# A change to a kernel

A Trainium2 kernel in Tile. Each change is traced through the code before it is run; then its result is given, and at the end why.

## The reference

~~~python
import jax, jax.numpy as jnp
from jax import lax
import numpy as np
D_MODEL = 1024
BATCH = 1
SEQ = 1024
DEPTH = 1
GRID_W = 64
CTX_LEN = 256
D_MIX = D_MODEL
D_ATTN = D_MIX // 2
D_CONV = D_MIX - D_ATTN
HEAD_DIM = 64
N_HEADS = D_ATTN // HEAD_DIM
WIN_H = 8
WIN_W = 16
CONV_K = 3
ROPE_THETA = 10000.0
RMS_EPS = 1e-6
SPLIT_POINTS = (D_ATTN, 2 * D_ATTN, 3 * D_ATTN, 4 * D_ATTN,
                4 * D_ATTN + D_CONV, 4 * D_ATTN + 2 * D_CONV, 4 * D_ATTN + 3 * D_CONV)
D_IN = 4 * D_ATTN + 4 * D_CONV
kernel_name = "hybrid_natten_shortconv_dit_block"
def rmsnorm(x, g):
    xf = x.astype(jnp.float32)
    y = xf * lax.rsqrt(jnp.mean(xf * xf, axis=-1, keepdims=True) + RMS_EPS)
    return (y * g.astype(jnp.float32)).astype(x.dtype)
def adaln(cond, w_ada, b_ada):
    m = jax.nn.silu(cond) @ w_ada + b_ada
    return jnp.split(m, 3, axis=-1)
def heads(t):
    return t.reshape(*t.shape[:-1], N_HEADS, HEAD_DIM)
def axial_rope(t, n_cols):
    S = t.shape[1]
    nf = HEAD_DIM // 4
    inv = ROPE_THETA ** (-jnp.arange(nf, dtype=jnp.float32) / nf)
    pos = jnp.arange(S, dtype=jnp.int32)
    row = (pos // n_cols).astype(jnp.float32)
    col = (pos % n_cols).astype(jnp.float32)
    ang = jnp.stack([row[:, None] * inv, col[:, None] * inv], axis=1)
    cos = jnp.cos(ang)[:, None, :, None, :]
    sin = jnp.sin(ang)[:, None, :, None, :]
    tf = t.astype(jnp.float32).reshape(*t.shape[:-1], 2, 2, nf)
    rot = jnp.stack([-tf[..., 1, :], tf[..., 0, :]], axis=-2)
    return (tf * cos + rot * sin).reshape(t.shape).astype(t.dtype)
def neighbourhood_attention(q, k, v, kc, vc, rpb):
    Bn, S, H, Dh = q.shape
    rows = S // GRID_W
    wh = min(WIN_H, rows)
    scale = Dh ** -0.5
    q_plain = q.reshape(Bn, rows, GRID_W, H, Dh)
    q_rot = axial_rope(q, GRID_W).reshape(Bn, rows, GRID_W, H, Dh)
    k_rot = axial_rope(k, GRID_W).reshape(Bn, rows, GRID_W, H, Dh)
    v_g = v.reshape(Bn, rows, GRID_W, H, Dh)
    qi = jnp.arange(rows)
    row_start = jnp.clip(qi - wh // 2, 0, rows - wh)
    row_idx = row_start[:, None] + jnp.arange(wh)[None, :]
    k_rows = k_rot[:, row_idx]
    v_rows = v_g[:, row_idx]
    cols = jnp.arange(GRID_W)
    col_start = jnp.clip(cols - WIN_W // 2, 0, GRID_W - WIN_W)
    col_valid = (cols[None, :] >= col_start[:, None]) & (cols[None, :] < col_start[:, None] + WIN_W)
    dr = row_idx - qi[:, None] + (WIN_H - 1)
    dc = jnp.clip(cols[None, :] - cols[:, None] + (WIN_W - 1), 0, 2 * WIN_W - 2)
    bias = rpb[:, dr[:, None, :, None], dc[None, :, None, :]].astype(jnp.float32)
    s_lat = jnp.einsum('biqhd,birkhd->bhiqrk', q_rot, k_rows,
                       preferred_element_type=jnp.float32) * scale + bias
    s_lat = jnp.where(col_valid[:, None, :], s_lat, -jnp.inf)
    s_ctx = jnp.einsum('biqhd,blhd->bhiql', q_plain, kc,
                       preferred_element_type=jnp.float32) * scale
    n_lat = wh * GRID_W
    s = jnp.concatenate([s_lat.reshape(*s_lat.shape[:4], n_lat), s_ctx], axis=-1)
    p = jax.nn.softmax(s, axis=-1).astype(v.dtype)
    p_lat = p[..., :n_lat].reshape(s_lat.shape)
    p_ctx = p[..., n_lat:]
    o = (jnp.einsum('bhiqrk,birkhd->biqhd', p_lat, v_rows)
         + jnp.einsum('bhiql,blhd->biqhd', p_ctx, vc))
    return o.reshape(Bn, S, H * Dh)
def context_attention(qc, kc, vc):
    Bn, L, H, Dh = qc.shape
    s = jnp.einsum('blhd,bmhd->bhlm', qc, kc, preferred_element_type=jnp.float32) * (Dh ** -0.5)
    p = jax.nn.softmax(s, axis=-1).astype(vc.dtype)
    return jnp.einsum('bhlm,bmhd->blhd', p, vc).reshape(Bn, L, H * Dh)
def centred_short_conv(u, w, b):
    L = u.shape[1]
    pad = CONV_K // 2
    up = jnp.pad(u, ((0, 0), (pad, pad), (0, 0)))
    y = b
    for i in range(CONV_K):
        y = y + up[:, i:i + L] * w[i]
    return y
def gated_short_conv(u, bg, cg, zc, conv_w, conv_b):
    return bg * centred_short_conv(cg * u, conv_w, conv_b) * jax.nn.silu(zc)
def hybrid_layer(x, ctx, c, c_ctx, w_ada, b_ada, norm_g, w_in, q_norm_g, k_norm_g,
                 rpb, conv_w, conv_b, w_out, update_ctx):
    shift, scale, gate = adaln(c, w_ada, b_ada)
    shift_c, scale_c, gate_c = adaln(c_ctx, w_ada, b_ada)
    h = rmsnorm(x, norm_g) * (1 + scale[:, None]) + shift[:, None]
    hc = rmsnorm(ctx, norm_g) * (1 + scale_c) + shift_c
    q, k, v, za, u, bg, cg, zc = jnp.split(h @ w_in, SPLIT_POINTS, axis=-1)
    q = rmsnorm(heads(q), q_norm_g)
    k = rmsnorm(heads(k), k_norm_g)
    if update_ctx:
        qc, kc, vc, zac, uc, bgc, cgc, zcc = jnp.split(hc @ w_in, SPLIT_POINTS, axis=-1)
    else:
        kc, vc = jnp.split(hc @ w_in[:, D_ATTN:3 * D_ATTN], 2, axis=-1)
    kc = rmsnorm(heads(kc), k_norm_g)
    vc = heads(vc)
    attn = neighbourhood_attention(q, k, heads(v), kc, vc, rpb) * jax.nn.silu(za)
    conv = gated_short_conv(u, bg, cg, zc, conv_w, conv_b)
    x_new = x + gate[:, None] * (jnp.concatenate([attn, conv], axis=-1) @ w_out)
    if update_ctx:
        qc = rmsnorm(heads(qc), q_norm_g)
        attn_c = context_attention(qc, kc, vc) * jax.nn.silu(zac)
        conv_c = gated_short_conv(uc, bgc, cgc, zcc, conv_w, conv_b)
        ctx_new = ctx + gate_c * (jnp.concatenate([attn_c, conv_c], axis=-1) @ w_out)
    else:
        ctx_new = ctx
    return x_new, ctx_new
def setup_inputs(seed: int = 0) -> dict:
    key = jax.random.key(seed)
    ks = jax.random.split(key, 14)
    f32 = jnp.float32
    x = jax.random.normal(ks[0], (BATCH, SEQ, D_MODEL), f32)
    c = jax.random.normal(ks[1], (BATCH, D_MODEL), f32)
    ctx = jax.random.normal(ks[2], (BATCH, CTX_LEN, D_MODEL), f32)
    c_ctx = jax.random.normal(ks[3], (D_MODEL,), f32)
    w_ada = jax.random.normal(ks[4], (DEPTH, D_MODEL, 3 * D_MODEL), f32) * (0.5 * D_MODEL ** -0.5)
    b_ada = jax.random.normal(ks[5], (DEPTH, 3 * D_MODEL), f32) * 0.01
    norm_g = 1.0 + 0.1 * jax.random.normal(ks[6], (DEPTH, D_MODEL), f32)
    w_in = jax.random.normal(ks[7], (DEPTH, D_MODEL, D_IN), f32) * D_MODEL ** -0.5
    q_norm_g = 1.0 + 0.1 * jax.random.normal(ks[8], (DEPTH, HEAD_DIM), f32)
    k_norm_g = 1.0 + 0.1 * jax.random.normal(ks[9], (DEPTH, HEAD_DIM), f32)
    rpb = 0.1 * jax.random.normal(ks[10], (DEPTH, N_HEADS, 2 * WIN_H - 1, 2 * WIN_W - 1), f32)
    conv_w = jax.random.normal(ks[11], (DEPTH, CONV_K, D_CONV), f32) * CONV_K ** -0.5
    conv_b = 0.01 * jax.random.normal(ks[12], (DEPTH, D_CONV), f32)
    w_out = jax.random.normal(ks[13], (DEPTH, D_MIX, D_MODEL), f32) * D_MIX ** -0.5
    return {"x": x, "c": c, "ctx": ctx, "c_ctx": c_ctx, "w_ada": w_ada, "b_ada": b_ada,
            "norm_g": norm_g, "w_in": w_in, "q_norm_g": q_norm_g, "k_norm_g": k_norm_g,
            "rpb": rpb, "conv_w": conv_w, "conv_b": conv_b, "w_out": w_out}
def reference(x, c, ctx, c_ctx, w_ada, b_ada, norm_g, w_in, q_norm_g, k_norm_g,
              rpb, conv_w, conv_b, w_out):
    for l in range(DEPTH):
        x, ctx = hybrid_layer(x, ctx, c, c_ctx, w_ada[l], b_ada[l], norm_g[l], w_in[l],
                              q_norm_g[l], k_norm_g[l], rpb[l], conv_w[l], conv_b[l], w_out[l],
                              update_ctx=(l < DEPTH - 1))
    return x
_drawn_inputs = setup_inputs
def setup_inputs(seed=0):
    import zlib
    import numpy as np
    out = dict(_drawn_inputs(seed))
    spreads = {}
    factors = {'ctx': 6.223,
     'b_ada': 7.052,
     'q_norm_g': 8.0,
     'k_norm_g': 8.0,
     'rpb': 50.423,
     'conv_b': 36.693}
    for name, (base, spread) in spreads.items():
        noise = np.random.default_rng([zlib.crc32(name.encode()), seed]).standard_normal(out[name].shape)
        drawn = base * np.exp(spread * noise) if base else spread * noise
        out[name] = __import__('jax').numpy.asarray(drawn.astype(out[name].dtype))
    for name, factor in factors.items():
        out[name] = (out[name] * factor).astype(out[name].dtype)
    return out
~~~

## The kernel

This version passes the check below. Parts that the changes do not touch are left out, as marked.

~~~python
from contextlib import ExitStack
import numpy as np
import concourse.bacc as bacc
import concourse.bass as bass
import concourse.tile as tile
from concourse import bass_isa, mybir
from concourse.bass_utils import run_bass_kernel_spmd
F32 = mybir.dt.float32
F32R = mybir.dt.float32r
BF16 = mybir.dt.bfloat16
AF = mybir.ActivationFunctionType
ALU = mybir.AluOpType
# ... lines 13 to 15 left out
P = 128
D = 1024
T = 1024
L = 256
KT = D // P
GW, GH = 64, 16
NB = 8
NH, HD = 8, 64
# ... lines 24 to 27 left out
def body(tc, es, x, c, ctxt, c_ctx, w_ada, b_ada, norm_g, w_in, q_g, k_g, rpbr, conv_w, conv_b,
         w_out, cst, out):
    nc = tc.nc
    pe, act, dve, pool, sp = nc.tensor, nc.scalar, nc.vector, nc.gpsimd, nc.sync
    def sbuf(name, side=None, bufs=1):
        kw = {} if side is None else {"side": side}
# ... lines 34 to 36 left out
    def mm3(ps, ah, al, bh, bl, first, last):
        pe.matmul(ps, ah, bh, start=first, stop=False)
        pe.matmul(ps, ah, bl, start=False, stop=False)
        pe.matmul(ps, al, bh, start=False, stop=last)
    dr = es.enter_context(tc.tile_pool(name="dr", bufs=1, space=DRAM))
    hc_d = dr.tile([KT, P, 2 * L], F32, name="hc_d")
    t2_d = dr.tile([8, NH * 31, 24], F32, name="t2_d")
    t3_d = dr.tile([NH, 16, 8, 384], F32, name="t3_d")
    o_d = dr.tile([NPAIR, P, T], F32, name="o_d")
    t_d = dr.tile([4, P, T], F32, name="t_d")
    z_d = dr.tile([KT, P, T], F32, name="z_d")
    g_d = dr.tile([1, D], F32, name="g_d")
    rs_d = dr.tile([NH, 2, 512], F32, name="rs_d")
    ri_d = dr.tile([NH, 2, 512], F32, name="ri_d")
    cp = es.enter_context(sbuf("cp"))
    cs = cp.tile([P, cst.shape[1] - P - 2], F32, name="cs")
    ci = cp.tile([P, P + 2], F32, name="ci")
    sp.dma_start(ci, cst[:, 0:P + 2])
    ident, comb = ci[:, 0:P], ci[0:4, P:P + 2]
    o = 0
    cos_t = cs[:, o:o + 512].rearrange("p (b d) -> p b d", b=NB); o += 512
    sin_t = cs[:, o:o + 512].rearrange("p (b d) -> p b d", b=NB); o += 512
# ... lines 59 to 61 left out
    rows = [(c[0], 8), (c_ctx, 8), (norm_g[0], 8), (b_ada[0, 0:2048], 16),
            (conv_w[0], 12), (conv_b[0], 4)]
    r = 0
    for src, n in rows:
        if len(src.shape) == 2:
            sp.dma_start(vec[r:r + n], src.rearrange("t (a p) -> (t a) p", p=P))
        else:
            sp.dma_start(vec[r:r + n], src.rearrange("(a p) -> a p", p=P))
# ... lines 70 to 82 left out
    hs = ExitStack()
    hpool = hs.enter_context(sbuf("hpool", side="right"))
    hh = [hpool.tile([P, T], F32R, name=f"hh{k}") for k in range(KT)]
    hl = [hpool.tile([P, T], F32R, name=f"hl{k}") for k in range(KT)]
    class Pair:
        pass
    def load_chunk(pp, col, k, bufs=8):
        raw = pp.tile([P, 3, P], F32, name="wr", tag="wr", bufs=2)
        sp.dma_start(raw, bass.AP(w_in.tensor, w_in.offset + (k * P) * 4096 + col,
                                  [[4096, P], [512, 3], [1, P]]))
        raw = raw[:].rearrange("p a b -> p (a b)")
        wh = pp.tile([P, 384], F32R, name="wh", tag="wh", bufs=bufs)
        wl = pp.tile([P, 384], F32R, name="wl", tag="wl", bufs=bufs)
        act.copy(wh, raw)
        dve.tensor_tensor(wl, raw, wh[:].bitcast(F32), ALU.subtract)
        return wh, wl
    def head_rms(pp, ps, qn, n):
        sq = pp.tile([P, 256], F32, name="sq", tag="sq", bufs=2)
        act.activation(sq[:, :n * HD], ps[:, :n * HD], AF.Square)
        ss = pp.tile([P, 4], F32, name="ss", tag="ss", bufs=3)
        dve.tensor_reduce(ss[:, :n], sq[:, :n * HD].rearrange("p (h d) -> p h d", d=HD), AX.X, ALU.add)
        pool.tensor_scalar(ss[:, :n], ss[:, :n], 1.0 / HD, EPS, ALU.mult, ALU.add)
        pool.tensor_tensor(ss[:, :n], ss[:, :n], mhalf[:, :n], ALU.pow)
        for h in range(n):
            dve.scalar_tensor_tensor(qn[:, h * HD:(h + 1) * HD], ps[:, h * HD:(h + 1) * HD],
                                     ss[:, h:h + 1], gqk[:, 1 if n == 2 else h // 2],
                                     ALU.mult, ALU.mult)
    def put_v(vh, vl, ps):
        src = ps.rearrange("p (s d) -> p s d", s=2)
        v2 = vh.rearrange("p (a d) -> p a d", d=HD)[:, 0:3:2]
        l2 = vl.rearrange("p (a d) -> p a d", d=HD)[:, 0:3:2]
        act.copy(v2, src)
        dve.tensor_tensor(l2, src, v2.bitcast(F32), ALU.subtract)
    def put_k(kt, kl, ps, at, n):
        a, b = slice(0, 64), slice(64, P)
        cols = slice(at, at + n)
        act.copy(kt[a, 0, cols], ps[a])
        act.copy(kt[b, 1, cols], ps[b])
        dve.tensor_tensor(kl[a, cols], ps[a], kt[a, 0, cols].bitcast(F32), ALU.subtract)
        dve.tensor_tensor(kl[b, cols], ps[b], kt[b, 1, cols].bitcast(F32), ALU.subtract)
# ... lines 123 to 132 stand in the diff
        dve.tensor_tensor(rot[:].rearrange("p (h d) -> p h d", h=4),
                          qn[:].rearrange("p (h d) -> p h d", h=4),
                          cos_t[:, t:t + 1].broadcast_to([P, 4, HD]), ALU.mult)
        for f in range(2):
            sn = sin_t[:, t].rearrange("p (o a f i) -> p o a f i", o=1, a=2, f=2)[:, :, :, f]
            pool.tensor_tensor(t4[:, :, :, f], q4[:, :, :, 1 - f],
                               sn.broadcast_to([P, 4, 2, 16]), ALU.mult)
        dve.tensor_tensor(rot, rot, tmp, ALU.add)
        return qn, rot
    def put_qk(psT, tag, pr, two, t0):
        pA = psT.tile([P, 2, 2, P], F32, name="trA", tag=tag, bufs=2)
        pB = psT.tile([P, 512], F32, name="trB", tag=tag, bufs=2)
        for i, (qn, rot) in enumerate(two):
            pe.transpose(pA[:, 0, i], rot[:, 0:P], ident)
            pe.transpose(pA[:, 1, i], qn[:, 0:P], ident)
            pe.transpose(pB[:, i * P:(i + 1) * P], rot[:, P:256], ident)
        a, b = slice(0, 64), slice(64, P)
        cols = slice(t0 * P, (t0 + 2) * P)
        src = pA[:].rearrange("p k i d -> p k (i d)")
        act.copy(pr.q[a, :, 0, cols], src[a])
        act.copy(pr.q[b, :, 1, cols], src[b])
        dve.tensor_tensor(pr.q[b, :, 0, cols], src[a], pr.q[a, :, 0, cols].bitcast(F32), ALU.subtract)
        dve.tensor_tensor(pr.q[a, :, 1, cols], src[b], pr.q[b, :, 1, cols].bitcast(F32), ALU.subtract)
        put_k(pr.k, pr.kl, pB[:, :256], t0 * P, 256)
    def ctx_part(pp, psT, pr, ch):
        acc = [psT.tile([P, 512], F32, name="cacc", tag="S", bufs=2) for _ in range(2)]
        for k in range(KT):
            hcs = pp.tile([P, 2, L], F32R, name="hcs", tag="hcs", bufs=3)
            sp.dma_start(hcs[:].bitcast(F32), hc_d[k].rearrange("p (a t) -> p a t", a=2))
            wh, wl = ch[k]
            for i in range(2):
                mm3(acc[i][:, :256], hcs[:, 0, i * P:(i + 1) * P], hcs[:, 1, i * P:(i + 1) * P],
# ... lines 165 to 171 stand in the diff
        put_k(pr.kc, pr.klc, pB[:, :256], 0, 256)
    def proj_tile(psT, ch, t, ks=range(KT), ps=None):
        if ps is None:
            ps = psT.tile([P, 512], F32, name="pacc", tag="SO"[t % 2], bufs=2)
        for k in ks:
            wh, wl = ch[k]
            mm3(ps[:, :384], hh[k][:, t * P:(t + 1) * P], hl[k][:, t * P:(t + 1) * P],
                wh, wl, k == 0, k == KT - 1)
        return ps
    def unit(col):
        raw = uw.tile([P, KT, P], F32, name="uraw", tag="uraw", bufs=1)
        sp.dma_start(raw, w_in[0, :, col:col + P].rearrange("(k p) n -> p k n", p=P))
        wh = uw.tile([P, KT, P], F32R, name="uh", tag="uh", bufs=2)
        wl = uw.tile([P, KT, P], F32R, name="ul", tag="ul", bufs=2)
        act.copy(wh, raw)
        dve.tensor_tensor(wl, raw, wh[:].bitcast(F32), ALU.subtract)
        for half in range(2):
            ps = psm.tile([P, 512], F32, name="pu", tag="U", bufs=2)
            cols = slice(half * 512, (half + 1) * 512)
            for k in range(KT):
                mm3(ps, wh[:, k], wl[:, k], hh[k][:, cols], hl[k][:, cols], k == 0, k == KT - 1)
            yield half, ps
    def blocked(v):
        return v.rearrange("p (b r c) -> p b r c", b=4, r=16)
    def natural(v, half):
        return v.rearrange("p (r b c) -> p b r c", r=16, b=8)[:, 4 * half:4 * half + 4]
    def z_col(f):
        return CZA + f * P if f < 4 else CZC + (f - 4) * P
    def spill_z(f):
        for half, ps in unit(z_col(f)):
            zb = cvp.tile([P, 512], F32, name="zb", tag="ub", bufs=2)
            act.copy(zb, ps)
            sp.dma_start(z_d[f, :, half * 512:(half + 1) * 512], zb)
    def conv_group(i, done=None):
        def halves_of(col):
            return enumerate(done[col]) if done else unit(col + i * P)
        cu = cvp.tile([P, T + 2], F32, name="cu", tag="cu", bufs=1)
        pool.memset(cu[:, 0:1], 0.0)
        pool.memset(cu[:, T + 1:T + 2], 0.0)
        ub = {}
        for half, ps in halves_of(CU):
            ub[half] = cvp.tile([P, 512], F32, name="ub", tag="ub", bufs=2)
            act.copy(ub[half], ps)
        for half, ps in halves_of(CCG):
            dve.tensor_tensor(natural(cu[:, 1:T + 1], half), blocked(ps), blocked(ub[half][:]), ALU.mult)
        cv = cvp.tile([P, T], F32, name="cv", tag="cv", bufs=1)
        pool.tensor_scalar(cv, cu[:, 1:T + 1], cw[:, 4 + i:5 + i], cb[:, i:i + 1], ALU.mult, ALU.add)
        dve.scalar_tensor_tensor(cv, cu[:, 0:T], cw[:, i:i + 1], cv, ALU.mult, ALU.add)
        dve.scalar_tensor_tensor(cv, cu[:, 2:T + 2], cw[:, 8 + i:9 + i], cv, ALU.mult, ALU.add)
        for half, ps in halves_of(CBG):
            tb = cvp.tile([P, 512], F32, name="tb", tag="ub", bufs=2)
            dve.tensor_tensor(blocked(tb[:]), blocked(ps), natural(cv[:], half), ALU.mult)
            sp.dma_start(t_d[i, :, half * 512:(half + 1) * 512], tb)
    uw = es.enter_context(sbuf("uw"))
    cvs = ExitStack()
    cvp = cvs.enter_context(sbuf("cvp"))
    xs = ExitStack()
# ... lines 229 to 231 left out
    xp = xs.enter_context(sbuf("xp", side="right"))
    pst = ExitStack()
    ps0 = pst.enter_context(psum("ps0"))
    pv = ps0.tile([P, 512], F32, name="pv", tag="tr", bufs=8)
    pe.transpose(pv[:, :nvec], vec[:nvec], ident[:nvec, :nvec])
    dve.tensor_copy(vecT, pv[:, :nvec])
    act.activation(c2[:].rearrange("p a k -> p (a k)"), vecT[:, 0:16], AF.Silu)
    dve.tensor_scalar(b1, bsc, 1.0, None, ALU.add)
    c4 = cp.tile([P, KT, 4], F32R, name="c4")
    c4h = c4[:, :, 0:2].rearrange("p k a -> p a k")
    act.copy(c4h, c2)
    dve.tensor_tensor(c4[:, :, 2:4].rearrange("p k a -> p a k"), c2, c4h.bitcast(F32), ALU.subtract)
    def load_slab(k):
        parts = []
        for j in range(2):
            s = sl.tile([P, KT, P], F32, name="slab", tag="slab", bufs=3)
            sp.dma_start(s, bass.AP(w_ada.tensor, w_ada.offset + j * 1024 + k * P,
                                    [[3072, P], [3072 * P, KT], [1, P]]))
            parts.append(s)
        return parts
    def slab_mm(k, parts):
        sh = sl.tile([P, KT, 2, P], F32R, name="slabh", tag="slabh", bufs=1)
        so = sl.tile([P, KT, 2, P], F32R, name="slabl", tag="slabl", bufs=1)
        pr_ = ps0.tile([P, 512], F32, name="pr", tag="tr", bufs=8)
        for j in range(2):
            act.copy(sh[:, :, j], parts[j])
            dve.tensor_tensor(so[:, :, j], parts[j], sh[:, :, j].bitcast(F32), ALU.subtract)
# ... lines 259 to 263 left out
        act.copy(rw, pr_[:4, :256])
        pm = ps0.tile([P, 512], F32, name="pm", tag="tr", bufs=8)
        for j in range(2):
            pe.matmul(pm[:, 2 * j:2 * j + 2], rw[:, j * P:(j + 1) * P], comb,
                      start=(j == 0), stop=(j == 1), skip_group_check=True)
        abk = ab[:, k].rearrange("p (w j) -> p j w", w=2)
        dve.tensor_scalar(abk[:, 0], pm[:, 0:2], bsh[:, k:k + 1], None, ALU.add)
        dve.tensor_scalar(abk[:, 1], pm[:, 2:4], b1[:, k:k + 1], ng[:, k:k + 1], ALU.add, ALU.mult)
    def rms(xtile, n_name):
        sqj = xp.tile([P, D], BF16, name="sqj", tag="sqj", bufs=1)
        ss = xp.tile([P, 1], F32, name="xss", tag="xss", bufs=4)
        act.activation(sqj, xtile, AF.Square, accum_out=ss)
        pool.tensor_scalar(ss, ss, 1.0 / D, EPS, ALU.mult, ALU.add)
        pool.tensor_tensor(ss, ss, mhalf[:, 0:1], ALU.pow)
        dve.tensor_scalar(xtile, xtile, ss, None, ALU.mult)
    slabs = {0: load_slab(0)}
    xT = [xt.tile([P, T], F32, name=f"xT{k}") for k in range(KT)]
    slab_mm(0, slabs[0])
    for g in range(4):
        two = []
        for i in range(2):
            t = 2 * g + i
            xx = xp.tile([P, D], F32, name="xx", tag="xx", bufs=4)
            sp.dma_start(xx, x[0, t * P:(t + 1) * P])
            rms(xx, t)
            two.append(xx)
        for k2 in range(KT // 2):
            pt = ps0.tile([P, 2, 256], F32, name="pt", tag="tr", bufs=8)
            for kk in range(2):
                for i in range(2):
                    k = 2 * k2 + kk
                    pe.transpose(pt[:, kk, i * P:(i + 1) * P], two[i][:, k * P:(k + 1) * P], ident)
            for kk in range(2):
                k = 2 * k2 + kk
                src = pt[:, kk].rearrange("p (r b c) -> p r b c", r=4, b=8)
                dst = xT[k][:].rearrange("p (b r c) -> p r b c", b=8, r=16)[:, 4 * g:4 * g + 4]
                if kk == 0:
                    act.copy(dst, src)
                else:
                    dve.tensor_copy(dst, src)
    sp.dma_start(cs, cst[:, P + 2:])
    gqk = cp.tile([P, 2, HD], F32, name="gqk")
    sp.dma_start(gqk[:, 0], q_g.broadcast_to([P, HD]))
    sp.dma_start(gqk[:, 1], k_g.broadcast_to([P, HD]))
    dve.tensor_scalar(gqk[:, 0], gqk[:, 0], 0.125, None, ALU.mult)
    acc0 = [[ps0.tile([P, 512], F32, name=f"acc{u}{i}", tag="tr", bufs=8) for i in range(2)] for u in range(3)]
    xcs = []
    for k in range(KT):
        if k + 1 < KT:
            slabs[k + 1] = load_slab(k + 1)
        wh, wl = load_chunk(pp0, CU, k, 3)
        dve.tensor_scalar(xT[k], xT[k], ab[:, k, 1:2], ab[:, k, 0:1], ALU.mult, ALU.add)
        act.copy(hh[k], xT[k])
        dve.tensor_tensor(hl[k], xT[k], hh[k][:].bitcast(F32), ALU.subtract)
        if k + 1 < KT:
            slab_mm(k + 1, slabs[k + 1])
        for u in range(3):
            for half in range(2):
                uc, cols = slice(u * P, (u + 1) * P), slice(half * 512, (half + 1) * 512)
                mm3(acc0[u][half], wh[:, uc], wl[:, uc], hh[k][:, cols], hl[k][:, cols], k == 0, k == KT - 1)
    for i in range(2):
        xx = xp.tile([P, D], F32, name="xx", tag="xx", bufs=4)
        sp.dma_start(xx, ctxt[0, i * P:(i + 1) * P])
        rms(xx, 8 + i)
        xcs.append(xx)
    for k2 in range(KT // 2):
        pt = ps0.tile([P, 2, 256], F32, name="pt", tag="tr", bufs=8)
        for kk in range(2):
            k = 2 * k2 + kk
            for i in range(2):
                pe.transpose(pt[:, kk, i * P:(i + 1) * P], xcs[i][:, k * P:(k + 1) * P], ident)
        for kk in range(2):
            k = 2 * k2 + kk
            hcw = xp.tile([P, L], F32, name="hcw", tag="hcw", bufs=2)
            hcs = xp.tile([P, 2, L], F32, name="hco", tag="hco", bufs=2)
            hch = xp.tile([P, L], F32R, name="hch", tag="hch", bufs=2)
            act.activation(hcw, pt[:, kk], AF.Identity, bias=ab[:, k, 2:3], scale=ab[:, k, 3:4])
            act.copy(hch, hcw)
            hcl = xp.tile([P, L], F32R, name="hcl", tag="hcl", bufs=2)
            dve.tensor_tensor(hcl, hcw, hch[:].bitcast(F32), ALU.subtract)
            sp.dma_start(hc_d[k, :, 0:L], hch[:].bitcast(F32))
            sp.dma_start(hc_d[k, :, L:2 * L], hcl[:].bitcast(F32))
    conv_group(0, {u: acc0[n] for n, u in enumerate((CU, CBG, CCG))})
    xs.close()
    pst.close()
    psm = es.enter_context(psum("psm"))
    prs = ExitStack()
    prp = prs.enter_context(sbuf("prp", side="right"))
    pr = Pair()
    pr.q = prp.tile([P, 2, 2, T], F32R, name="q_s")
    pr.k = prp.tile([P, 2, T], F32R, name="k_s")
    pr.kl = prp.tile([P, T], F32R, name="k_l")
    pr.vh = prp.tile([P, NB, 192], F32R, name="v_h")
    pr.vl = prp.tile([P, NB, 192], F32R, name="v_l")
    pr.kc = prp.tile([P, 2, L], F32R, name="kc_s")
    pr.klc = prp.tile([P, L], F32R, name="kc_l")
    pr.vch = prp.tile([P, 2, 192], F32R, name="vc_h")
    pr.vcl = prp.tile([P, 2, 192], F32R, name="vc_l")
    for v, val in ((pr.vh, 1.0), (pr.vl, 0.0), (pr.vch, 1.0), (pr.vcl, 0.0)):
        pool.memset(v[:, :, 64:128].bitcast(F32), val)
    for kc in range(8):
        sp.dma_start(t2_d[kc], bass.AP(rpbr.tensor, rpbr.offset + 7 - kc, [[31, NH * 31], [1, 24]]))
    t2 = t2_d[:]
    for kr in range(16):
# ... lines 368 to 502 stand in the diff
    def gate_part():
        gacc = cvp.tile([P, D], F32, name="gacc", tag="cv", bufs=1)
        pool.memset(gacc, 0.0)
        sp.dma_start(gacc[0:1], b_ada[0:1, 2 * D:3 * D])
        for q in range(8):
            gs = uw.tile([P, KT, P], F32, name="gs", tag="uraw", bufs=1)
            sp.dma_start(gs, bass.AP(w_ada.tensor, w_ada.offset + 2 * D + q * P,
                                     [[3072, P], [3072 * P, KT], [1, P]]))
            ga = gacc[:, q * P:(q + 1) * P]
            for kt in range(KT):
                dve.scalar_tensor_tensor(ga, gs[:, kt], c2[:, 0, kt:kt + 1], ga, ALU.mult, ALU.add)
        for nh in range(2):
            ps = psm.tile([P, 512], F32, name="pgate", tag="U", bufs=2)
            pe.matmul(ps, ones, gacc[:, nh * 512:(nh + 1) * 512], start=True, stop=True)
            gr = cvp.tile([P, 512], F32, name="gr", tag="ub", bufs=2)
            act.copy(gr[0:1], ps[0:1])
            sp.dma_start(g_d[:, nh * 512:(nh + 1) * 512], gr[0:1])
    direct = (1, 2, 3)
    for i in range(4):
        if i:
            conv_group(i)
        spill_z(4 + i)
    gate_part()
    spill_z(0)
    cvs.close()
    op = es.enter_context(sbuf("op"))
    yh = [op.tile([P, T], F32R, name=f"yh{f}") for f in range(KT)]
    yl = [op.tile([P, T], F32R, name=f"yl{f}") for f in range(KT)]
    def load_wo(wp, nh, f):
        raw = op.tile([P, 512], F32, name="woraw", tag="woraw", bufs=2)
        sp.dma_start(raw, w_out[0, f * P:(f + 1) * P, nh * 512:(nh + 1) * 512])
        wh = wp.tile([P, 512], F32R, name=f"woh{f}")
        wl = wp.tile([P, 512], F32R, name=f"wol{f}")
        act.copy(wh, raw)
        dve.tensor_tensor(wl, raw, wh[:].bitcast(F32), ALU.subtract)
        return wh, wl
    gate = op.tile([P, D], F32, name="gate")
    sp.dma_start(gate, g_d.broadcast_to([P, D]))
    forder = [4, 5, 6, 7, 0, 1, 2, 3]
    def gated(f, half, z):
        cols = slice(half * 512, (half + 1) * 512)
        zs = op.tile([P, 512], F32, name="zs", tag="zs", bufs=2)
        tb = op.tile([P, 512], F32, name="zt", tag="zt", bufs=2)
        sp.dma_start(tb, (o_d[f] if f < 4 else t_d[f - 4])[:, cols])
        if z is None:
            sp.dma_start(zs, z_d[f, :, cols])
            z = zs
        act.activation(zs, z, AF.Silu)
        dve.tensor_tensor(tb, tb, zs, ALU.mult)
        act.copy(natural(yh[f][:], half), blocked(tb[:]))
        dve.tensor_tensor(natural(yl[f][:], half), blocked(tb[:]),
                          natural(yh[f][:].bitcast(F32), half), ALU.subtract)
# ... lines 555 to 561 left out
    wp0 = es.enter_context(sbuf("wp0"))
    wo = [{f: load_wo(wp0, 0, f) for f in forder}]
    hs.close()
    wp1 = es.enter_context(sbuf("wp1", side="right"))
    wo.append({f: load_wo(wp1, 1, f) for f in forder})
    for nh in range(2):
        cols = slice(nh * 512, (nh + 1) * 512)
        for t in range(NB):
            rows = slice(t * P, (t + 1) * P)
            ps = psm.tile([P, 512], F32, name="pout", tag="U", bufs=2)
            for f in forder:
                mm3(ps, yh[f][:, rows], yl[f][:, rows], *wo[nh][f], f == forder[0], f == forder[-1])
            xr = op.tile([P, 512], F32, name="xr", tag="zt", bufs=2)
            sp.dma_start(xr, x[0, rows, cols])
            ot = op.tile([P, 512], F32, name="ot", tag="zs", bufs=2)
            dve.tensor_tensor(ot, ps, gate[:, cols], ALU.mult)
            pool.tensor_tensor(ot, ot, xr, ALU.add)
            sp.dma_start(out[0, rows, cols], ot)
def constants():
    p = np.arange(P)
    nf = HD // 4
    inv = np.power(10000.0, -np.arange(nf, dtype=np.float64) / nf).astype(np.float32)
    row = (p // 8).astype(np.float32)[:, None, None] + np.zeros((1, NB, 1), np.float32)
    col = (p % 8).astype(np.float32)[:, None, None] + 8.0 * np.arange(NB, dtype=np.float32)[None, :, None]
    ang = np.stack([row * inv, col * inv], axis=2).astype(np.float32)
    cos, sin = (f(ang.astype(np.float64)).astype(np.float32) for f in (np.cos, np.sin))
    cos = np.stack([cos, cos], axis=3)
    sin = np.stack([-sin, sin], axis=3)
    kr, kc = (p // 8)[:, None, None], (p % 8)[:, None, None]
    qr, q = np.arange(16)[None, :, None], (np.arange(24) - 8)[None, None, :]
    start = np.clip(qr - 4, 0, GH - 8)
    rowok = (kr >= start) & (kr < start + 8)
    colok = (kc - q >= -8) & (kc - q < 8)
    m_int = np.where(rowok & colok, np.float32(0), np.float32(NEG))
    m_row = np.where(rowok, np.float32(0), np.float32(NEG))[:, :, 0]
    comb = np.eye(2)[p % 2]
    parts = [np.eye(P), comb, cos, sin, m_int, m_row]
    return np.concatenate([a.reshape(P, -1).astype(np.float32) for a in parts], axis=1)
_INS = ["x", "c", "ctx", "c_ctx", "w_ada", "b_ada", "norm_g", "w_in", "q_norm_g", "k_norm_g", "rpb",
        "conv_w", "conv_b", "w_out"]
def kernel(**inputs):
    nc = bacc.Bacc("TRN2", target_bir_lowering=False, num_devices=1)
    arrays = {n: np.ascontiguousarray(inputs[n]) for n in _INS}
    rpb = arrays["rpb"][0]
    padded = np.zeros((NH, 31, 31), rpb.dtype)
    padded[:, 8:23] = rpb[:, ::-1, ::-1]
    arrays["rpb"] = padded
    arrays["cst"] = constants()
    aps = [nc.dram_tensor(f"in_{n}", a.shape, mybir.dt.from_np(a.dtype), kind="ExternalInput").ap()
           for n, a in arrays.items()]
    out = nc.dram_tensor("out", (1, T, D), F32, kind="ExternalOutput").ap()
    with tile.TileContext(nc) as tc, ExitStack() as es:
        body(tc, es, *aps, out)
    r = run_bass_kernel_spmd(nc, [{f"in_{n}": a for n, a in arrays.items()}], core_ids=[0])
    return r.results[0]["out"]
~~~

## The check

Each version is built for the chip and then run in the instruction-level simulator with its race detector on. The run must end, and the outputs must be finite and agree with the reference within bounds. A version can fail by a data race, a semaphore race, a deadlock, NaN or inf, wrong values, a read of memory that it has not written, or a refusal by the build. The simulator fills memory that was never written with NaN and refuses most reads of bytes that still belong to an earlier tile. Tile gives a tile its slot at its first write; tiles of one tag take their slots in the order in which the code first writes them, while other ready work may be reordered; a deadlock over slots is found when the kernel is built.

## Change 1, to the kernel above

~~~diff
--- before.py
+++ after.py
@@ -123,10 +123,10 @@
         act.copy(kt[b, 0, cols], ps[a])
         act.copy(kt[a, 1, cols], ps[b])
     def evict_tile(pp, pr, ps, t):
-        qn = pp.tile([P, 256], F32, name="qn", tag="qn", bufs=3)
+        qn = pp.tile([P, 256], F32, name="qn", tag="qn", bufs=4)
         head_rms(pp, ps, qn, 4)
         put_v(pr.vh[:, t], pr.vl[:, t], ps[:, 256:384])
-        rot = pp.tile([P, 256], F32, name="rot", tag="rot", bufs=3)
+        rot = pp.tile([P, 256], F32, name="rot", tag="rot", bufs=4)
         tmp = pp.tile([P, 256], F32, name="rtmp", tag="rtmp", bufs=2)
         q4 = qn[:].rearrange("p (h a f i) -> p h a f i", h=4, a=2, f=2)
         t4 = tmp[:].rearrange("p (h a f i) -> p h a f i", h=4, a=2, f=2)
@@ -165,7 +165,7 @@
                     wh[:, P:384], wl[:, P:384], k == 0, k == KT - 1)
         pB = psT.tile([P, 512], F32, name="trC", tag="C", bufs=2)
         for i in range(2):
-            qn = pp.tile([P, 256], F32, name="qn", tag="qn", bufs=3)
+            qn = pp.tile([P, 256], F32, name="qn", tag="qn", bufs=4)
             head_rms(pp, acc[i], qn, 2)
             put_v(pr.vch[:, i], pr.vcl[:, i], acc[i][:, P:256])
             pe.transpose(pB[:, i * P:(i + 1) * P], qn[:, 0:P], ident)
@@ -368,135 +368,172 @@
         sp.dma_start(t3_d[:, kr], bass.AP(t2.tensor, t2.offset + (15 - kr) * 24,
                                           [[744, NH], [NH * 744, 8], [1, 384]]))
     def attention(ap, p):
-        for s in range(2):
-            h = 2 * p + s
-            rows = slice(64 * s, 64 * s + 64)
-            vcol = slice(64 * s, 64 * s + P)
+        mx = ap.tile([P, T], F32, name="mx")
+        mg = ap.tile([P, T], F32, name="mg")
+        late = []
+        steps = [(hd, g) for hd in (head(ap, p, s, mx, mg, late) for s in range(2)) for g in range(4)]
+        for n in range(len(steps) + 1):
+            if n < len(steps):
+                hd, g = steps[n]
+                hd.scores_of(g)
+            if n:
+                hd, g = steps[n - 1]
+                hd.out_of(g)
+            for f in [f for at, f in late if at <= n]:
+                f()
+            late[:] = [(at, f) for at, f in late if at > n]
+            for k, (at, f) in enumerate(late):
+                if at < 0:
+                    late[k] = (n + 2, f)
+        for at, f in late:
+            f()
+    class head:
+        def __init__(self, ap, p, s, mx, mg, late):
+            self.ap, self.p, self.s, self.mx, self.mg, self.late = ap, p, s, mx, mg, late
+            self.h = 2 * p + s
+            self.begun = False
+        def begin(self):
+            ap, h = self.ap, self.h
+            self.begun = True
+            self.rows = slice(64 * self.s, 64 * self.s + 64)
+            self.vcol = slice(64 * self.s, 64 * self.s + P)
             bm = ap.tile([P, 16, 24], F32, name="bm", tag="bm", bufs=2)
-            be = ap.tile([P, 2, 16, 8], F32, name="be", tag="be", bufs=2)
+            be = ap.tile([P, 2, 16, 8], F32, name="be", tag="be", bufs=1)
             bf = bm[:].rearrange("p a b -> p (a b)")
             sp.dma_start(bf, t3_d[h].rearrange("a b c -> (a b) c"))
             mr = m_row.rearrange("p (a o) -> p a o", o=1).broadcast_to([P, 16, 8])
             pool.tensor_tensor(be[:, 0], bm[:, :, 0:8], mr, ALU.add)
             pool.tensor_tensor(be[:, 1], bm[:, :, 16:24], mr, ALU.add)
             pool.tensor_tensor(bf, bf, m_int, ALU.add)
-            bmv = bm[:].rearrange("p r (o c) -> p o r c", o=3)
-            mx = ap.tile([P, T], F32, name="mx", tag="mx", bufs=2)
-            mg = ap.tile([P, T], F32, name="mg", tag="mg", bufs=1)
-            po = [psm.tile([P, 512], F32, name="po", tag="O", bufs=2) for _ in range(2)]
-            begun = [False, False]
-            sbt, cps = {}, {}
-            def ctx_scores(g):
-                pc = psm.tile([P, 2, 256], F32, name="pc", tag="C", bufs=2)
-                q = pr.q[:, 1, s, g * 256:(g + 1) * 256]
-                for i in range(2):
-                    pe.matmul(pc[:, i], pr.kc[:, s, i * P:(i + 1) * P], q,
-                              start=(i == 0), stop=False, skip_group_check=True)
-                    pe.matmul(pc[:, i], pr.klc[rows, i * P:(i + 1) * P], q[rows],
-                              start=False, stop=(i == 1), skip_group_check=True)
-                sc = ap.tile([P, 2, 256], F32, name="sc", tag="sc", bufs=3)
-                act.copy(sc, pc)
-                dve.tensor_tensor(mx[:, g * 256:(g + 1) * 256], pc[:, 0], sc[:, 1], ALU.max)
-                cps[g] = sc
-            def scores(j):
-                lo, hi = max(j - 1, 0), min(j + 1, NB - 1)
-                n = (hi - lo + 1) * P
-                ps = psm.tile([P, 512], F32, name="pss", tag="S", bufs=2)
-                q = pr.q[:, 0, s, lo * P:(hi + 1) * P]
-                pe.matmul(ps[:, :n], pr.k[:, s, j * P:(j + 1) * P], q, start=True, stop=False)
-                pe.matmul(ps[:, :n], pr.kl[rows, j * P:(j + 1) * P], q[rows], start=False, stop=True)
-                sb = ap.tile([P, 384], F32, name="sb", tag="sb", bufs=5)
-                pv = ps[:, :n].rearrange("p (o r c) -> p o r c", r=16, c=8)
-                sv = sb[:, :n].rearrange("p (o r c) -> p o r c", r=16, c=8)
-                o0 = lo - j + 1
-                parts = [(0, hi - lo + 1, bmv[:, o0:o0 + hi - lo + 1])]
-                if j == 1:
-                    parts = [(0, 1, be[:, 0:1]), (1, 3, bmv[:, 1:3])]
-                if j == NB - 2:
-                    parts = [(0, 2, bmv[:, 0:2]), (2, 3, be[:, 1:2])]
-                for a, b, bias in parts:
-                    dve.tensor_tensor(sv[:, a:b], pv[:, a:b], bias, ALU.add)
-                m = mx[:, lo * P:(hi + 1) * P]
-                dve.tensor_tensor(m, m, sb[:, :n], ALU.max)
-                sbt[j] = (sb, lo, hi, n)
-            def halves(shape, tag, bufs):
-                ph = ap.tile(shape, F32R, name="ph" + tag, tag="ph" + tag, bufs=bufs)
-                pl = ap.tile(shape, F32R, name="pl" + tag, tag="pl" + tag, bufs=bufs)
-                return ph, pl
-            def pv(bank, cols, vh, vl, ph, pl, last):
-                o_ = po[bank][:, cols]
-                pe.matmul(o_, vh, ph, start=not begun[bank], stop=False, skip_group_check=True)
-                pe.matmul(o_, vh, pl, start=False, stop=False, skip_group_check=True)
-                pe.matmul(o_, vl, ph, start=False, stop=last, skip_group_check=True)
-                begun[bank] = True
-            def lat_out(j):
-                sb, lo, hi, n = sbt.pop(j)
-                w = sb[:, :n]
-                dve.tensor_tensor(w, w, mg[:, lo * P:(hi + 1) * P], ALU.subtract)
-                act.activation(w, w, AF.Exp)
-                ph, pl = halves([P, 384], "l", 4)
-                act.copy(ph[:, :n], w)
-                dve.tensor_tensor(pl[:, :n], w, ph[:, :n].bitcast(F32), ALU.subtract)
-                for a, b in ((lo, min(hi, 3)), (max(lo, 4), hi)):
-                    if a <= b:
-                        src = slice((a - lo) * P, (b + 1 - lo) * P)
-                        pv(a // 4, slice((a % 4) * P, (b % 4 + 1) * P), pr.vh[:, j, vcol],
-                           pr.vl[:, j, vcol], ph[:, src], pl[:, src], (a // 4, j) in ((0, 4), (1, 7)))
-            def ctx_out(g):
-                sc = cps.pop(g)
-                m = mg[:, g * 256:(g + 1) * 256].rearrange("p (o q) -> p o q", o=1)
-                dve.tensor_tensor(sc, sc, m.broadcast_to([P, 2, 256]), ALU.subtract)
-                act.activation(sc, sc, AF.Exp)
-                ph, pl = halves([P, 2, 256], "c", 2)
-                act.copy(ph, sc)
-                pool.tensor_tensor(pl, sc, ph[:].bitcast(F32), ALU.subtract)
-                for i in range(2):
-                    pv(g // 2, slice((g % 2) * 256, (g % 2 + 1) * 256), pr.vch[:, i, vcol],
-                       pr.vcl[:, i, vcol], ph[:, i], pl[:, i], False)
-            def finish(bank):
-                cols = slice(bank * 512, (bank + 1) * 512)
-                r0 = 64 - 64 * s
-                ob = ap.tile([P, 512], F32, name="ob", tag="ob", bufs=2)
-                rb = ap.tile([P, 512], F32, name="rb", tag="rb", bufs=1)
-                act.copy(ob, po[bank])
-                sp.dma_start(rs_d[h, bank:bank + 1], ob[r0:r0 + 1])
-                ri = ap.tile([P, 4], F32, name="ri", tag="ri", bufs=2)
-                sp.dma_start(ri, rs_d[h, bank].rearrange("(p c) -> p c", c=4))
+            self.be, self.bmv = be, bm[:].rearrange("p r (o c) -> p o r c", o=3)
+            self.po = [psm.tile([P, 512], F32, name="po", tag="O", bufs=2) for _ in range(2)]
+            self.bank = [False, False]
+            self.sbt, self.cps = {}, {}
+        def scores_of(self, g):
+            if not self.begun:
+                self.begin()
+            for j in ((0, 1, 2), (3, 4), (5, 6), (7,))[g]:
+                if j == 0:
+                    self.ctx_scores(0)
+                if j % 2 and j + 1 < NB:
+                    self.ctx_scores((j + 1) // 2)
+                self.scores(j)
+            cols = slice(g * 256, (g + 1) * 256)
+            pool.partition_all_reduce(self.mg[:, cols], self.mx[:, cols], P, bass_isa.ReduceOp.max)
+        def out_of(self, g):
+            for j in ((0,), (1, 2), (3, 4), (5, 6, 7))[g]:
+                self.lat_sub(j)
+            self.ctx_out(g)
+            for j in ((0,), (1, 2), (3, 4), (5, 6, 7))[g]:
+                self.lat_out(j)
+            if g == 2:
+                self.finish(0)
+            if g == 3:
+                self.finish(1)
+        def ctx_scores(self, g):
+            ap, s, rows, mx = self.ap, self.s, self.rows, self.mx
+            pc = psm.tile([P, 2, 256], F32, name="pc", tag="C", bufs=2)
+            q = pr.q[:, 1, s, g * 256:(g + 1) * 256]
+            for i in range(2):
+                pe.matmul(pc[:, i], pr.kc[:, s, i * P:(i + 1) * P], q,
+                          start=(i == 0), stop=False, skip_group_check=True)
+                pe.matmul(pc[:, i], pr.klc[rows, i * P:(i + 1) * P], q[rows],
+                          start=False, stop=(i == 1), skip_group_check=True)
+            sc = ap.tile([P, 2, 256], F32, name="sc", tag="sc", bufs=4)
+            act.copy(sc, pc)
+            dve.tensor_tensor(mx[:, g * 256:(g + 1) * 256], pc[:, 0], sc[:, 1], ALU.max)
+            self.cps[g] = sc
+        def scores(self, j):
+            ap, s, rows, mx, be, bmv = self.ap, self.s, self.rows, self.mx, self.be, self.bmv
+            lo, hi = max(j - 1, 0), min(j + 1, NB - 1)
+            n = (hi - lo + 1) * P
+            ps = psm.tile([P, 512], F32, name="pss", tag="S", bufs=2)
+            q = pr.q[:, 0, s, lo * P:(hi + 1) * P]
+            pe.matmul(ps[:, :n], pr.k[:, s, j * P:(j + 1) * P], q, start=True, stop=False)
+            pe.matmul(ps[:, :n], pr.kl[rows, j * P:(j + 1) * P], q[rows], start=False, stop=True)
+            sb = ap.tile([P, 384], F32, name="sb", tag="sb", bufs=8)
+            pv = ps[:, :n].rearrange("p (o r c) -> p o r c", r=16, c=8)
+            sv = sb[:, :n].rearrange("p (o r c) -> p o r c", r=16, c=8)
+            o0 = lo - j + 1
+            parts = [(0, hi - lo + 1, bmv[:, o0:o0 + hi - lo + 1])]
+            if j == 1:
+                parts = [(0, 1, be[:, 0:1]), (1, 3, bmv[:, 1:3])]
+            if j == NB - 2:
+                parts = [(0, 2, bmv[:, 0:2]), (2, 3, be[:, 1:2])]
+            for a, b, bias in parts:
+                dve.tensor_tensor(sv[:, a:b], pv[:, a:b], bias, ALU.add)
+            m = mx[:, lo * P:(hi + 1) * P]
+            dve.tensor_tensor(m, m, sb[:, :n], ALU.max)
+            self.sbt[j] = (sb, lo, hi, n)
+        def pv(self, bank, cols, vh, vl, ph, pl, last):
+            o_ = self.po[bank][:, cols]
+            pe.matmul(o_, vh, ph, start=not self.bank[bank], stop=False, skip_group_check=True)
+            pe.matmul(o_, vh, pl, start=False, stop=False, skip_group_check=True)
+            pe.matmul(o_, vl, ph, start=False, stop=last, skip_group_check=True)
+            self.bank[bank] = True
+        def lat_sub(self, j):
+            sb, lo, hi, n = self.sbt[j]
+            w = sb[:, :n]
+            dve.tensor_tensor(w, w, self.mg[:, lo * P:(hi + 1) * P], ALU.subtract)
+            act.activation(w, w, AF.Exp)
+        def lat_out(self, j):
+            ap, vcol = self.ap, self.vcol
+            sb, lo, hi, n = self.sbt.pop(j)
+            w = sb[:, :n]
+            ph = ap.tile([P, 384], F32R, name="phl", tag="phl", bufs=4)
+            pl = ap.tile([P, 384], F32R, name="pll", tag="pll", bufs=3)
+            act.copy(ph[:, :n], w)
+            dve.tensor_tensor(pl[:, :n], w, ph[:, :n].bitcast(F32), ALU.subtract)
+            for a, b in ((lo, min(hi, 3)), (max(lo, 4), hi)):
+                if a <= b:
+                    src = slice((a - lo) * P, (b + 1 - lo) * P)
+                    self.pv(a // 4, slice((a % 4) * P, (b % 4 + 1) * P), pr.vh[:, j, vcol],
+                            pr.vl[:, j, vcol], ph[:, src], pl[:, src], (a // 4, j) in ((0, 4), (1, 7)))
+        def ctx_out(self, g):
+            ap, vcol = self.ap, self.vcol
+            sc = self.cps.pop(g)
+            m = self.mg[:, g * 256:(g + 1) * 256].rearrange("p (o q) -> p o q", o=1)
+            dve.tensor_tensor(sc, sc, m.broadcast_to([P, 2, 256]), ALU.subtract)
+            act.activation(sc, sc, AF.Exp)
+            ph = ap.tile([P, 2, 256], F32R, name="phc", tag="phc", bufs=2)
+            pl = ap.tile([P, 2, 256], F32R, name="plc", tag="plc", bufs=2)
+            act.copy(ph, sc)
+            pool.tensor_tensor(pl, sc, ph[:].bitcast(F32), ALU.subtract)
+            for i in range(2):
+                self.pv(g // 2, slice((g % 2) * 256, (g % 2 + 1) * 256), pr.vch[:, i, vcol],
+                        pr.vcl[:, i, vcol], ph[:, i], pl[:, i], False)
+        def finish(self, bank):
+            ap, h, rows, p = self.ap, self.h, self.rows, self.p
+            cols = slice(bank * 512, (bank + 1) * 512)
+            r0 = 64 - 64 * self.s
+            ob = ap.tile([P, 512], F32, name="ob", tag="ob", bufs=2)
+            rb = ap.tile([P, 512], F32, name="rb", tag="rb", bufs=1)
+            act.copy(ob, self.po[bank])
+            sp.dma_start(rs_d[h, bank:bank + 1], ob[r0:r0 + 1])
+            ri = ap.tile([P, 4], F32, name="ri", tag="ri", bufs=2)
+            sp.dma_start(ri, rs_d[h, bank].rearrange("(p c) -> p c", c=4))
+            def norm():
                 dve.reciprocal(ri, ri)
                 sp.dma_start(ri_d[h, bank].rearrange("(p c) -> p c", c=4), ri)
                 sp.dma_start(rb[rows], ri_d[h, bank:bank + 1].broadcast_to([64, 512]))
-                dve.tensor_tensor(ob[rows], ob[rows], rb[rows], ALU.mult)
+                self.late.append((-1, scale))
+            def scale():
+                pool.tensor_tensor(ob[rows], ob[rows], rb[rows], ALU.mult)
                 sp.dma_start(o_d[p, rows, cols], ob[rows])
-            ctx_scores(0)
-            for j in range(NB):
-                if j % 2 and j + 1 < NB:
-                    ctx_scores((j + 1) // 2)
-                scores(j)
-                g = {2: 0, 4: 1, 6: 2, 7: 3}.get(j)
-                if g is None:
-                    continue
-                cols = slice(g * 256, (g + 1) * 256)
-                pool.partition_all_reduce(mg[:, cols], mx[:, cols], P, bass_isa.ReduceOp.max)
-                for jj in {0: (0,), 1: (1, 2), 2: (3, 4), 3: (5, 6, 7)}[g]:
-                    if jj == 5:
-                        ctx_out(3)
-                    lat_out(jj)
-                if g < 3:
-                    ctx_out(g)
-                if g == 2:
-                    finish(0)
-                if g == 3:
-                    finish(1)
+            self.late.append((-1, norm))
     for p in range(NPAIR):
         with sbuf("ppn") as pp:
             ch = [load_chunk(pp, CQ + p * P, k) for k in range(KT)]
-            two = []
-            for t in range(NB):
-                two.append(evict_tile(pp, pr, proj_tile(psm, ch, t), t))
-                if t % 2:
-                    put_qk(psm, "C", pr, two, t - 1)
-                    two = []
             ctx_part(pp, psm, pr, ch)
+            ev = {}
+            for t in range(NB + 1):
+                if t < NB:
+                    ps = proj_tile(psm, ch, t)
+                if t % 2 == 1 and t >= 3 or t == NB:
+                    t0 = t - 3 if t < NB else t - 2
+                    put_qk(psm, "C", pr, [ev.pop(t0), ev.pop(t0 + 1)], t0)
+                if t < NB:
+                    ev[t] = evict_tile(pp, pr, ps, t)
         with sbuf("att") as ap:
             attention(ap, p)
     prs.close()
~~~

### Trace

1. The hunks in order.
   - `evict_tile`: tags `qn` and `rot` go from 3 to 4 slots.
   - `ctx_part`: the same `qn` count.
   - `attention`: becomes a driver over eight `(head, g)` steps. `mx` and `mg` are one tile each, shared by both heads. A list `late` holds postponed work.
   - `class head`: holds the old closures. `be` has 1 slot, `sc` 4, `sb` 8, `pll` 3. The context term now precedes the latent term in `po`. The normalisation is split into `norm` and `scale`.
   - Projection loop: `ctx_part` moves first, and `put_qk` lags by one pair.

2. Slots of `qn` and `rot`: can the lag exhaust four? At t=3 `put_qk` pops tiles 0 and 1 before `evict_tile(3)` writes its tiles, so 0, 1, 2 are live. At t=5, 2, 3, 4 are live. At t=7 the pair is 4, 5, and at t=8 `t0 = t - 2` gives 6, 7. Every pair is transposed once and at most three tiles are unread when a new one is written. Four slots suffice.

3. Projection PSUM: `pacc` alternates tags S and O with two slots each, and `proj_tile(t)` is written before `evict_tile(t)` reads it. No pacc is held past its own trip; `cacc` in S is read inside `ctx_part`. At t=8 no projection is made and the leftover `ps` is not used.

4. Maxima: is each `mg` quarter complete when reduced? g=0 runs j=0,1,2, which cover blocks 0 and 1 with `ctx_scores(0)`. `ctx_scores(1)` initialises columns 256:512 before `scores(1)` touches block 2. g=1 adds j=3,4 for blocks 2,3; g=2 adds 5,6 for blocks 4,5; g=3 adds 7. Each quarter has all its contributors. In `out_of(1)`, j=2 reads blocks 1 to 3, whose reductions were issued in g=0 and g=1; `out_of(3)` with j=5 reads from block 4.

5. Sharing of `mx` and `mg` between heads: at n=4 head 1 runs `scores_of(0)`, writing `mx` 0:512 and `mg` 0:256, before head 0's `out_of(3)`. That reads `mg` from column 512 up (j=5 has lo=4, and context is 768:1024). Head 0's reductions of `mx` were already traced at n=0..3, and Tile tracks those reads before head 1's writes. The overwritten quarter has no later reader from head 0.

6. Slots in attention. Live `sb` counts: 3 after n=0, 5 at n=1, 4 after out 0, 6 at n=2, 4, 5 at n=3, 3, then 6 at n=4. Eight slots hold that. Live `sc`: 2, 3, 2, 3, 2, 2, 1, then 3 at n=4; four slots hold it. `be` of head 0 is last read at j=6 (n=2), and head 1 writes it at n=4.

7. `po`: head 1's bank 0 tile is first written at n=5, by `ctx_out(0)` through `start=not self.bank[bank]`. Head 0's bank 0 is copied out in `finish(0)` at n=3 and bank 1 at n=4. Within a bank the first matmul has start on columns 0:256. The Trainium skill's PSUM page says that clears the written bits of the whole 2 KiB bank on the quadrants written, so the first context matmul on 256:512 overwrites. `vch[..., vcol]` is 128 wide, so all four quadrants are cleared. The stops at (0,4) and (1,7) remain last in each bank.

8. The `late` list: does every appended function run? By hand at n=3, after head 0's `out_of(2)`: `finish(0)` copies `ob`, stores `rs_d`, loads `ri`, and runs `self.late.append((-1, norm))`. `self.late` is the driver's own list, so it is `[(-1, norm)]`.
   - `for f in [f for at, f in late if at <= n]`: -1 <= 3 holds, so `norm` runs at once, in the same step.
   - `norm` takes the reciprocal, stores `ri_d`, loads `rb` and runs `self.late.append((-1, scale))`. The list comprehension was evaluated already, so `scale` is not called in this loop. `late` is `[(-1, norm), (-1, scale)]`.
   - `late[:] = [(at, f) for at, f in late if at > n]`: -1 > 3 is false for both. The list is empty.
   - `if at < 0: late[k] = (n + 2, f)` comes after the filter and sees nothing.
   So `scale` is dropped.

9. Could another trip or the tail rescue it? At n=4 `finish(1)` of head 0 follows the same path with -1 <= 4. At n=7 and n=8 head 1 repeats it. The tail `for at, f in late: f()` finds an empty list. So none of the 16 `scale` functions (4 pairs, 2 heads, 2 banks) runs.

10. Consequence: `scale` holds `sp.dma_start(o_d[p, rows, cols], ob[rows])`, which in the printed text is the only write of `o_d`; the removed closure held the old one. The reader remains in `gated`: `sp.dma_start(tb, (o_d[f] if f < 4 else t_d[f - 4])[:, cols])`. The calls to `gated` are in omitted lines, but `yh[f]` and `yl[f]` for f = 0..3 are consumed by the output matmuls through `forder`, and `gated` is their printed producer. For those f it loads bytes of `o_d` that nothing has written. As `o_d` has no first write, it never even receives contents before that read.

11. Remaining places: `rb` is written and never read, which breaks no dependency. `norm` reads `ri` after its DMA write. The names `pr` and `psm` inside the class resolve through `body`'s scope, and `head` is defined before `attention` is called. The space sum cannot be formed, since the SBUF helper's lines and several tiles are left out.

12. Weighing: everything in the pipelining closes except the `late` list, and that fault is fixed at trace time on every schedule. The forecast is a read of never-written DRAM in `o_d`. If such bytes were only handed on as their NaN fill, NaN would reach `tb`, `yh` and the output; a refusal of the unwritten tile at build is a lesser alternative. The read itself is met first.

Verdict before the run: it reads memory that it has not written, or goes out of bounds (chance of passing: 2 in 100).

### Result

The version produced NaN or inf.

~~~text
NonfiniteError: o_d_60 has 65536 nan elements, 100%
~~~

## Trying a fix

Steps 8 to 10 found this fault: `late` drops every `scale`. In the message, 65536 = 128 x 512 is one `o_d[f][:, cols]` half read in `gated`, and 100% NaN means that no `scale` wrote it. A repair can keep negative entries until they are dated.

~~~diff
--- before.py
+++ after.py
@@ -380,12 +380,12 @@
                 hd, g = steps[n - 1]
                 hd.out_of(g)
-            for f in [f for at, f in late if at <= n]:
+            for f in [f for at, f in late if 0 <= at <= n][::-1]:
                 f()
-            late[:] = [(at, f) for at, f in late if at > n]
+            late[:] = [(at, f) for at, f in late if at < 0 or at > n]
             for k, (at, f) in enumerate(late):
                 if at < 0:
-                    late[k] = (n + 2, f)
-        for at, f in late:
-            f()
+                    late[k] = (n + 1, f)
+        while late:
+            late.pop()[1]()
     class head:
         def __init__(self, ap, p, s, mx, mg, late):
~~~

Undated entries now survive, so all 16 `scale` calls run. Postponing brings the one `rb` slot and two `ob` slots into play. With `n + 1` and the reversed order, head 0 scales at n=5 and n=6, before its third `ob` at n=7, and each `scale` precedes the next `norm`, in the tail too. No slot count or space total changes. The remaining risk is a fault in the pipelined arithmetic that the NaN hid. Chance of passing: 88 in 100.

The patched version passed the check.

The pass confirms that the retained entries let `scale` store `o_d`; the patched version was not run on a chip. The patch cures the fault, but gives up one step of the written delay, `n + 2`. The reversed order and `n + 1` were not tested alone. The first try's "its third `ob`" is wrong: that tile is head 1's, from its `finish(0)` at n=7. Its count of 16 rests on left-out `NPAIR`.

## Why change 1 failed

The check states the deciding rule: memory never written is NaN, so a buffer's store has to be traced before its reader. Before the change, `finish` multiplied `ob` and stored it to `o_d` in its own body, so no list could lose the store.

A chip would be harmed too (not run): the code stores no attention result in `o_d`, so whatever bytes its DRAM holds would enter the output.

The trace in hindsight. The forecast was right about the fault and the buffer, but its verdict named a read of unwritten memory as the kind, while the result is NaN or inf, which step 12 had mentioned only as a conditional outcome. Step 8 decided it, step 9 closed the tail, and step 10 named the reader. The build made no refusal.

The slot counts hold: live `sb` peaks at 6 of 8 and live `sc` at 3 of 4. The 16 dropped calls take four pairs, and `NPAIR` is defined in left-out lines, though `f < 4` in `gated` fits it. Step 10 rested on left-out calls to `gated`. The pass of the patched version bears out steps 2, 4, 5 and 7, which cleared other parts of the pipelining.

To carry over. When a change postpones work through a list of callbacks, run the list by hand for one entry that appends another, checking the order of call, filter and renumbering. Then confirm that the callback holding the only store to a buffer is really called before that buffer's reader.
